# A change to a kernel

A Trainium2 kernel in Tile for eight cores. Each change is traced through the code before it is run; then its result is given, and at the end why.

## The inputs

From the reference program:

~~~python
D_MODEL = 1024
BATCH = 1
SEQ = 2048
DEPTH = 1
DEC_BATCH = 1
DEC_SEQ = 512
PAST_LEN = 128
N_MIXERS = 4
D_FF = 4 * D_MODEL
EPS = 1e-6
POOL_WINDOWS = (2, 4, 8, 16)
N_POOL_GROUPS = len(POOL_WINDOWS)
POOL_GROUP = D_MODEL // N_POOL_GROUPS
CONV_WIDTH = 31
SGU_WIDTH = D_MODEL
SGU_HEADS = 4
SGU_HEAD_DIM = SGU_WIDTH // SGU_HEADS
SGU_CHUNK = 128
FNET_GROUPS = 4
FNET_GROUP = D_MODEL // FNET_GROUPS
N_POOL_LAYERS = (DEPTH - 0 + N_MIXERS - 1) // N_MIXERS
N_CONV_LAYERS = (DEPTH - 1 + N_MIXERS - 1) // N_MIXERS
N_SGU_LAYERS = (DEPTH - 2 + N_MIXERS - 1) // N_MIXERS
N_FNET_LAYERS = (DEPTH - 3 + N_MIXERS - 1) // N_MIXERS
kernel_name = "interleaved_pool_conv_sgu_fourier_encoder"
_drawn_inputs = setup_float32
def setup_float32(seed: int = 0) -> dict:
    key = jax.random.key(0)
    ks = jax.random.split(key, 32)
    D = D_MODEL
    def nrm(k, shape, scale):
        return jax.random.normal(k, shape, jnp.float32) * scale
    def gain(k, shape):
        return 1.0 + 0.05 * jax.random.normal(k, shape, jnp.float32)
    return {
        "x_prompt": nrm(ks[0], (BATCH, SEQ, D), 1.0),
        "x_sample": nrm(ks[1], (DEC_BATCH, DEC_SEQ, D), 1.0),
        "norm_mix_g": gain(ks[2], (DEPTH, D)),
        "norm_mlp_g": gain(ks[3], (DEPTH, D)),
        "w_up": nrm(ks[4], (DEPTH, D, D_FF), D ** -0.5),
        "w_down": nrm(ks[5], (DEPTH, D_FF, D), D_FF ** -0.5),
        "final_norm_g": gain(ks[6], (D,)),
        "pool_w": nrm(ks[7], (N_POOL_LAYERS, N_POOL_GROUPS, POOL_GROUP, POOL_GROUP), POOL_GROUP ** -0.5),
        "pool_scale": gain(ks[8], (N_POOL_LAYERS, D)),
        "conv_w_in": nrm(ks[9], (N_CONV_LAYERS, D, 2 * D), D ** -0.5),
        "conv_b_in": nrm(ks[10], (N_CONV_LAYERS, 2 * D), 0.02),
        "conv_dw": nrm(ks[11], (N_CONV_LAYERS, CONV_WIDTH, D), CONV_WIDTH ** -0.5),
        "conv_dw_b": nrm(ks[12], (N_CONV_LAYERS, D), 0.02),
        "conv_ln_g": gain(ks[13], (N_CONV_LAYERS, D)),
        "conv_ln_b": nrm(ks[14], (N_CONV_LAYERS, D), 0.02),
        "conv_w_out": nrm(ks[15], (N_CONV_LAYERS, D, D), D ** -0.5),
        "conv_b_out": nrm(ks[16], (N_CONV_LAYERS, D), 0.02),
        "sgu_w_in": nrm(ks[17], (N_SGU_LAYERS, D, 2 * SGU_WIDTH), D ** -0.5),
        "sgu_b_in": nrm(ks[18], (N_SGU_LAYERS, 2 * SGU_WIDTH), 0.02),
        "sgu_ln_g": gain(ks[19], (N_SGU_LAYERS, SGU_WIDTH)),
        "sgu_ln_b": nrm(ks[20], (N_SGU_LAYERS, SGU_WIDTH), 0.02),
        "sgu_ws": nrm(ks[21], (N_SGU_LAYERS, SGU_HEADS, SGU_CHUNK, SGU_CHUNK), SGU_CHUNK ** -0.5),
        "sgu_bs": gain(ks[22], (N_SGU_LAYERS, SGU_HEADS, SGU_CHUNK)),
        "sgu_w_out": nrm(ks[23], (N_SGU_LAYERS, SGU_WIDTH, D), SGU_WIDTH ** -0.5),
        "sgu_b_out": nrm(ks[24], (N_SGU_LAYERS, D), 0.02),
        "fnet_w_out": nrm(ks[25], (N_FNET_LAYERS, D, D), D ** -0.5),
        "fnet_b_out": nrm(ks[26], (N_FNET_LAYERS, D), 0.02),
    }
def setup_float32(seed=0):
    import zlib
    import numpy as np
    out = dict(_drawn_inputs(seed))
    spreads = {}
    factors = {}
    for name, (base, spread) in spreads.items():
        noise = np.random.default_rng([zlib.crc32(name.encode()), seed]).standard_normal(out[name].shape)
        drawn = base * np.exp(spread * noise) if base else spread * noise
        out[name] = __import__('jax').numpy.asarray(drawn.astype(out[name].dtype))
    for name, factor in factors.items():
        out[name] = (out[name] * factor).astype(out[name].dtype)
    return out
def setup_inputs():
    return {k: jnp.asarray(v).astype(jnp.bfloat16) for k, v in setup_float32(0).items()}
~~~

## The kernel

This version passes the check below.

~~~python
from contextlib import ExitStack
import ml_dtypes
import numpy as np
import concourse.bass as bass
from concourse import mybir
from concourse.libnrt import PhysicalAddress, get_dma_mask_from_physical, physical_to_logical_core_id
D = 1024
F = 4096
S_P = 2048
S_S = 512
NP_ = 256
NS_ = 64
NT = NP_ + NS_
WINS = (2, 4, 8, 16)
EPS = 1e-6
KT = D // 128
FT = F // 128
ROWS = (128, 128, 112)
REACH = (((0, 136, 0),), ((120, 256, 0),), ((0, 8, 0), (248, 320, 8)))
WID = (136, 136, 80)
BOFF = (0, 4 * WID[0], 4 * (WID[0] + WID[1]))
NBAND = 4 * sum(WID)
TOEP = 144
NSTAT = 4 * TOEP + 128
NEND = 4 * WID[2] + NS_
def input_shard_spec():
    return {}
def _rank0_of(arm):
    first = arm.logical - arm.logical % 8
    for k in range(128):
        if physical_to_logical_core_id(k, arm.node_id_4) == first:
            return PhysicalAddress.from_phys(k, node_id=arm.node_id_4)
    raise AssertionError(first)
def _inside(g, t, lo, hi, win):
    a, b = np.maximum(t - win // 2, lo), np.minimum(t + win // 2, hi)
    return (g >= a) & (g < b), b - a
def _table():
    r, t = np.arange(128)[:, None], np.arange(TOEP)[None] - 8
    stat = [_inside(r, t, -999, 999, win)[0] / win - (r == t) for win in WINS] + [np.eye(128)]
    ends = np.zeros((8, ROWS[2], NEND), np.float32)
    for pid in range(8):
        own = 256 * pid
        rows_s = min(max(64 * pid - 8, 0), S_S - 80) + np.arange(80)[:, None]
        rows_p = np.concatenate([max(own - 8, 0) + np.arange(16), min(own + 248, S_P - 16) + np.arange(16)])[:, None]
        cols_s = 64 * pid + np.arange(64)[None]
        cols_p = own + np.concatenate([np.arange(8), 248 + np.arange(8)])[None]
        mine = (rows_p >= own) & (rows_p < own + 256)
        for w, win in enumerate(WINS):
            o = w * WID[2]
            full, cnt = _inside(rows_s, cols_s, 0, S_S, win)
            ends[pid, :80, o + 16:o + 80] = full / cnt - (rows_s == cols_s)
            full, cnt = _inside(rows_p, cols_p, 0, S_P, win)
            ends[pid, 80:, o:o + 16] = full / cnt - mine * _inside(rows_p, cols_p, -9999, 9999, win)[0] / win
        ends[pid, :80, 4 * WID[2]:] = rows_s == cols_s
    return np.concatenate(stat, 1).astype(ml_dtypes.bfloat16), ends.astype(ml_dtypes.bfloat16)
def kernel(tc, ins, outs):
    nc = tc.nc
    bf, f32 = mybir.dt.bfloat16, mybir.dt.float32
    AF, OP = mybir.ActivationFunctionType, mybir.AluOpType
    ENG = mybir.EngineType
    ts = bass.ts
    stat_np, ends_np = _table()
    stat_t = nc.inline_tensor(stat_np, name="band_table")
    ends_t = nc.inline_tensor(ends_np, name="ends_table")
    x_p, x_s = ins["x_prompt"][0], ins["x_sample"][0]
    w_up = ins["w_up"][0].rearrange("(k p) f -> p k f", p=128)
    w_dn = ins["w_down"][0].rearrange("(k p) d -> p k d", p=128)
    pool_w = ins["pool_w"][0].rearrange("g (c p) e -> p (g c) e", p=128)
    out_p, out_s = outs[0][0], outs[1][0]
    pid = nc.sync.partition_id()
    before = ((pid * 255) // 8) * 8
    after = ((pid * 4077 + 4095) // 128) * 8
    s0 = ((pid * 1004) // 128) * 8
    with ExitStack() as st:
        E = st.enter_context
        c = E(tc.sbuf_pool(name="c", bufs=1))
        wup_pool = E(tc.sbuf_pool(name="wup", bufs=5))
        wk = E(tc.sbuf_pool(name="wk", bufs=3))
        ps = E(tc.psum_pool(name="ps", bufs=8))
        pro = tc.sbuf_pool(name="pro", bufs=1)
        pr = pro.__enter__()
        def bank():
            return ps.tile([128, 512], f32, name="mm")
        pw = pr.tile([128, 8, 256], bf, name="pw")
        gv = pr.tile([24, 128], bf, name="gv")
        scb = pr.tile([128, D], bf, name="scb")
        xt = [pr.tile([128, D], bf, name=f"xt{r}") for r in range(3)]
        stat = pr.tile([128, NSTAT], bf, name="stat")
        ends = pr.tile([ROWS[2], NEND], bf, name="ends")
        nc.scalar.dma_start(out=stat[:], in_=stat_t[:, :])
        for i, n in enumerate(("norm_mix_g", "norm_mlp_g")):
            nc.gpsimd.dma_start(out=gv[8 * i:8 * i + 8], in_=ins[n][0].rearrange("(k p) -> k p", p=128))
        nc.gpsimd.dma_start(out=gv[16:24], in_=ins["final_norm_g"].rearrange("(k p) -> k p", p=128))
        nc.sync.dma_start(out=xt[0][:], in_=x_p[bass.ds(pid * 256, 128), :])
        nc.sync.dma_start(out=xt[1][:], in_=x_p[bass.ds(pid * 256 + 128, 128), :])
        nc.sync.dma_start(out=xt[2][0:80], in_=x_s[bass.ds(s0, 80), :])
        nc.sync.dma_start(out=xt[2][80:96], in_=x_p[bass.ds(before, 16), :])
        nc.sync.dma_start(out=xt[2][96:112], in_=x_p[bass.ds(after, 16), :])
        nc.sync.dma_start(out=ends[:], in_=ends_t[bass.ds(pid, 1)].rearrange("o p n -> (o p) n"))
        nc.sync.dma_start(out=scb[:], in_=ins["pool_scale"][0:1, :].to_broadcast([128, D]))
        for h in range(2):
            nc.sync.dma_start(out=pw[:, ts(h, 4)], in_=pool_w[:, ts(h, 4)])
        wub = []
        wdn = c.tile([128, FT, D], bf, name="wdn")
        def load_up(b):
            t = wup_pool.tile([128, KT, 512], bf, name="wub")
            for h in range(2 if b == 0 else 1):
                ks = slice(4 * h, 4 * h + 4) if b == 0 else slice(0, KT)
                nc.sync.dma_start(out=t[:, ks], in_=w_up[:, ks, ts(b, 512)])
            wub.append(t)
        for b in range(FT // 4):
            load_up(b)
        for h in range(2):
            for b in range(4):
                nc.sync.dma_start(out=wdn[:, ts(b, 8), ts(h, 512)], in_=w_dn[:, ts(b, 8), ts(h, 512)])
        ident = stat[:, 4 * TOEP:4 * TOEP + 128]
        warm = c.tile([128, 512], bf, name="warm")
        nc.vector.memset(warm[:], 1.0)
        ones = warm[:, 0:128]
        epst = c.tile([128, 1], f32, name="epst")
        nc.vector.memset(epst[:], EPS)
        ssq = pr.tile([128, 6], f32, name="ssq")
        nc.vector.memset(ssq[:], 1.0)
        rms = pr.tile([128, 4], f32, name="rms")
        nc.scalar.activation(out=rms[:, 3:4], in_=epst[:], func=AF.Sqrt)
        gcol = c.tile([128, 24], f32, name="gcol")
        pws = pr.tile([128, 8, 256], bf, name="pws")
        diag = c.tile([128, KT, 128], bf, name="diag")
        junk = pr.tile([128, D], bf, name="junk")
        junk2 = pr.tile([128, D], bf, name="junk2")
        s1 = pr.tile([128, 3], f32, name="s1")
        band = pr.tile([128, NBAND], bf, name="band")
        dT = pr.tile([128, KT, NT], bf, name="dT")
        sq2 = pr.tile([128, KT, NT], bf, name="sq2")
        x2g = c.tile([128, KT, NT], bf, name="x2g")
        x2r = c.tile([128, KT, NT], bf, name="x2r")
        a2T = c.tile([128, FT, NT], bf, name="a2T")
        s2b = c.tile([128, NT], f32, name="s2b")
        rms2 = c.tile([128, NT], f32, name="rms2")
        def dve_square(r, part, a, b):
            nc.vector.scalar_tensor_tensor(out=junk2[0:ROWS[r], a:b], in0=xt[r][0:ROWS[r], a:b], scalar=1.0,
                                           in1=xt[r][0:ROWS[r], a:b], op0=OP.mult, op1=OP.mult,
                                           accum_out=ssq[0:ROWS[r], part:part + 1])
        def act_square(r, part, a, b):
            nc.scalar.activation(out=junk[0:ROWS[r], a:b], in_=xt[r][0:ROWS[r], a:b], func=AF.Square,
                                 accum_out=ssq[0:ROWS[r], part:part + 1])
        def scale_band(r):
            n = ROWS[r]
            nc.vector.reciprocal(s1[0:n, r:r + 1], rms[0:n, r:r + 1])
            to = band[0:n, BOFF[r]:BOFF[r] + 4 * WID[r]]
            fr = ends[:, 0:4 * WID[2]]
            if r < 2:
                to = to.rearrange("p (w c) -> p w c", w=4)
                fr = stat[:, 0:4 * TOEP].rearrange("p (w c) -> p w c", w=4)[:, :, 8 - 8 * r:8 - 8 * r + WID[r]]
            nc.vector.tensor_scalar(out=to, in0=fr, scalar1=s1[0:n, r:r + 1], scalar2=None, op0=OP.mult)
        with tc.manual_schedule(engines={ENG.PE, ENG.DVE, ENG.Activation, ENG.Pool}):
            wp = bank()
            def spin(n):
                for i in range(n):
                    nc.tensor.matmul(wp[:], lhsT=ones, rhs=warm[:], start=True, stop=True)
            spin(14)
            def scale_pool(eng, a, n):
                eng.tensor_tensor(
                    out=pws[:, a:a + n].rearrange("p (g c) e -> p g c e", c=2),
                    in0=pw[:, a:a + n].rearrange("p (g c) e -> p g c e", c=2),
                    in1=scb[:, 128 * a:128 * (a + n)].rearrange("p (g c e) -> p g c e", g=n // 2, c=1).to_broadcast([128, n // 2, 2, 256]),
                    op=OP.mult)
            scale_pool(nc.gpsimd, 0, 2)
            px, pd = {}, {}
            def place(e):
                px[e] = bank()
                for r, (a, b) in enumerate(((0, 128), (128, 256), (256, 320))):
                    rhs = ident if r < 2 else ends[0:80, 4 * WID[2]:]
                    n = ROWS[r] if r < 2 else 80
                    nc.tensor.matmul(px[e][:, a:b], lhsT=xt[r][0:n, ts(e, 128)], rhs=rhs,
                                     start=(r == 0), stop=False, skip_group_check=True)
            def root(r):
                n = ROWS[r]
                nc.scalar.activation(out=rms[0:n, r:r + 1], in_=ssq[0:n, r:r + 1], func=AF.Sqrt, scale=1.0 / D, bias=epst[0:n])
            act_square(0, 0, 0, D)
            root(0)
            dve_square(1, 1, 0, D)
            act_square(2, 2, 0, D)
            root(1)
            root(2)
            gps = bank()
            nc.tensor.matmul(gps[:, 0:24], lhsT=gv[:], rhs=ident[0:24, 0:24], start=True, stop=True)
            scale_band(0)
            nc.vector.tensor_copy(gcol[:], gps[:, 0:24])
            scale_band(1)
            scale_band(2)
            scale_pool(nc.vector, 2, 2)
            for g in range(2, 4):
                scale_pool(nc.gpsimd, 2 * g, 2)
            def pooled(k, r):
                for i, (a, b, o) in enumerate(REACH[r]):
                    o += BOFF[r] + (k // 2) * WID[r]
                    nc.tensor.matmul(pd[k][:, a:b], lhsT=xt[r][0:ROWS[r], ts(k, 128)], rhs=band[0:ROWS[r], o:o + b - a],
                                     start=(r == 0), stop=(r == 2 and i == 1), skip_group_check=True)
            def drain_pooled(k):
                if k % 2:
                    nc.scalar.activation(out=dT[:, k], in_=pd[k][:, 0:NT], func=AF.Copy, scale=gcol[:, k:k + 1])
                else:
                    nc.vector.tensor_scalar(out=dT[:, k], in0=pd[k][:, 0:NT], scalar1=gcol[:, k:k + 1], scalar2=None, op0=OP.mult)
            def mix(e):
                g = e // 2
                for cc in range(2):
                    nc.tensor.matmul(px[e][:, 0:NT], lhsT=pws[:, 2 * g + cc, ts(e % 2, 128)], rhs=dT[:, 2 * g + cc],
                                     start=False, stop=(cc == 1), skip_group_check=True)
                nc.scalar.activation(out=x2r[:, e], in_=px[e][:, 0:NT], func=AF.Copy)
                nc.vector.tensor_scalar(out=x2g[:, e], in0=x2r[:, e], scalar1=gcol[:, 8 + e:9 + e], scalar2=None, op0=OP.mult)
                if e % 2:
                    nc.vector.tensor_tensor(out=sq2[:, e], in0=x2r[:, e], in1=x2r[:, e], op=OP.mult)
                else:
                    nc.gpsimd.tensor_tensor(out=sq2[:, e], in0=x2r[:, e], in1=x2r[:, e], op=OP.mult)
            place(0)
            place(1)
            for k in range(6):
                pd[k] = bank()
            for r in range(3):
                for k in range(6):
                    pooled(k, r)
                    if r == 2:
                        drain_pooled(k)
            zz = []
            def up_k(ft, k):
                b = wub[ft // 4]
                nc.tensor.matmul(zz[ft][:, 0:NT], lhsT=b[:, k, ts(ft % 4, 128)], rhs=x2g[:, k], start=(k == 0), stop=(k == KT - 1))
            def more_pooled(k):
                pd[k] = bank()
                for r in range(3):
                    pooled(k, r)
                drain_pooled(k)
            mix(0)
            mix(1)
            more_pooled(6)
            place(2)
            mix(2)
            more_pooled(7)
            place(3)
            mix(3)
            zz.append(bank())
            zz.append(bank())
            for e in range(4, KT):
                place(e)
                for ft in range(2):
                    up_k(ft, e - 4)
                mix(e)
            for k in range(4, KT):
                for ft in range(2):
                    up_k(ft, k)
            for j in range(KT):
                nc.gpsimd.tensor_scalar(out=diag[:, j], in0=ident, scalar1=gcol[:, 16 + j:17 + j], scalar2=None, op0=OP.mult)
            def up_evac(ft):
                t = wk.tile([128, NT], bf, name="relu")
                nc.vector.scalar_tensor_tensor(out=t[:], in0=zz[ft][:, 0:NT], scalar=0.0, in1=s2b[:], op0=OP.max, op1=OP.mult)
                nc.scalar.activation(out=a2T[:, ft], in_=t[:], func=AF.Square)
            def up(ft):
                zz.append(bank())
                for k in range(KT):
                    up_k(ft, k)
            q = bank()
            for e in range(KT):
                nc.tensor.matmul(q[:, 0:NT], lhsT=ones, rhs=sq2[:, e], start=(e == 0), stop=(e == KT - 1))
            nc.scalar.activation(out=rms2[:], in_=q[:, 0:NT], func=AF.Sqrt, scale=1.0 / D, bias=epst[:])
            nc.vector.reciprocal(s2b[:], rms2[:])
            up_evac(0)
            up_evac(1)
            for ft in range(2, FT):
                up(ft)
                up_evac(ft)
            pro.__exit__(None, None, None)
            rvp = E(tc.sbuf_pool(name="rvp", bufs=1, reuse_waits="tile"))
            rv = [rvp.tile([128, 8, D], bf, name="rv0"), rvp.tile([128, 8, D], bf, name="rv1"),
                  rvp.tile([128, 4, D], bf, name="rv2")]
            cc = E(tc.collective(replica_groups=[list(range(8))], shared_outs=[r[:] for r in rv], sems=3))
            def gather(ci, yo):
                for arm in tc.SwitchCoreId([ENG.Pool]):
                    rank = arm.logical % 8
                    if rank == 0:
                        if ci == 0:
                            cc.wait_entry_barrier(synchronizes=[r[:] for r in rv])
                        cc.wait_inc(cc.sems[ci], 3 * 16 + 4 * 8, acquire=[rv[ci][:]])
                        continue
                    to = _rank0_of(arm)
                    dst = rv[ci][:, rank] if ci < 2 else rv[2][64 * (rank % 2):64 * (rank % 2) + 64, rank // 2]
                    cc.remote_dma(dst, yo[:], remote_sem=cc.sems[ci], pid=to.pnc, routing_id=to.rid,
                                  dma_engine_mask=get_dma_mask_from_physical(arm.pa.phys, to.phys))
                first = pid == 0
                if ci < 2:
                    dst = out_p.rearrange("(r c p) d -> c p r d", c=2, p=128)[ci]
                    nc.sync.dma_start(out=dst[:, 0], in_=yo[:], cond=first)
                    nc.sync.dma_start(out=dst[:, 1:8], in_=rv[ci][:, 1:8], cond=first)
                else:
                    dst = out_s.rearrange("(s q) d -> q s d", q=128)
                    nc.sync.dma_start(out=out_s[0:64], in_=yo[:], cond=first)
                    nc.sync.dma_start(out=dst[64:128, 0], in_=rv[2][64:128, 0], cond=first)
                    nc.sync.dma_start(out=dst[:, 1:4], in_=rv[2][:, 1:4], cond=first)
            def down(j, c0, n):
                m = bank()
                for f in range(FT):
                    nc.tensor.matmul(m[:, 0:n], lhsT=wdn[:, f, ts(j, 128)], rhs=a2T[:, f, c0:c0 + n], start=(f == 0), stop=(f == FT - 1))
                u = wk.tile([128, 128], bf, name="u")
                nc.vector.tensor_tensor(out=u[:, 0:n], in0=m[:, 0:n], in1=x2r[:, j, c0:c0 + n], op=OP.add)
                sq = wk.tile([128, 128], bf, name="sq")
                nc.scalar.activation(out=sq[:, 0:n], in_=u[:, 0:n], func=AF.Square)
                return u, sq
            def post(j, n, u, sq, y, ss):
                nc.tensor.matmul(ss[0:n, 0:1], lhsT=sq[:, 0:n], rhs=ones[:, 0:1], start=(j == 0), stop=(j == KT - 1))
                nc.tensor.matmul(y[j // 4][0:n, ts(j % 4, 128)], lhsT=u[:, 0:n], rhs=diag[:, j], start=True, stop=True)
            def finish(ci, n, y, ss, yo):
                r3 = wk.tile([128, 1], f32, name="r3")
                s3 = wk.tile([128, 1], f32, name="s3")
                nc.scalar.activation(out=r3[0:n], in_=ss[0:n, 0:1], func=AF.Sqrt, scale=1.0 / D, bias=epst[0:n])
                nc.vector.reciprocal(s3[0:n], r3[0:n])
                nc.scalar.activation(out=yo[:, 0:512], in_=y[0][0:n], func=AF.Copy, scale=s3[0:n])
                nc.vector.tensor_scalar(out=yo[:, 512:1024], in0=y[1][0:n], scalar1=s3[0:n], scalar2=None, op0=OP.mult)
                gather(ci, yo)
            pend = None
            for ci, (c0, n) in enumerate(((0, 128), (128, 128), (256, 64))):
                y = (bank(), bank())
                ss = bank()
                yo = c.tile([n, D], bf, name=f"yo{ci}")
                for j in range(KT):
                    u, sq = down(j, c0, n)
                    if pend:
                        pend()
                    def pend(a=(j, n, u, sq, y, ss), b=(ci, n, y, ss, yo), last=(j == KT - 1)):
                        post(*a)
                        if last:
                            finish(*b)
            pend()
~~~

## The check

Each version is built for the chip and then run in the instruction-level simulator with its race detector on. The run must end, and the outputs must be finite and agree with the reference within bounds. A version can fail by a data race, a semaphore race, a deadlock, NaN or inf, wrong values, a read of memory that it has not written, or a refusal by the build. The simulator fills memory that was never written with NaN and refuses most reads of bytes that still belong to an earlier tile. Tile gives a tile its slot at its first write; tiles of one tag take their slots in the order in which the code first writes them, while other ready work may be reordered; a deadlock over slots is found when the kernel is built.

## Change 1, to the kernel above

~~~diff
--- before.py
+++ after.py
@@ -15,6 +15,7 @@
 EPS = 1e-6
 KT = D // 128
 FT = F // 128
+DS = D + 2
 ROWS = (128, 128, 112)
 REACH = (((0, 136, 0),), ((120, 256, 0),), ((0, 8, 0), (248, 320, 8)))
 WID = (136, 136, 80)
@@ -271,31 +272,43 @@
                 up_evac(ft)
             pro.__exit__(None, None, None)
             rvp = E(tc.sbuf_pool(name="rvp", bufs=1, reuse_waits="tile"))
-            rv = [rvp.tile([128, 8, D], bf, name="rv0"), rvp.tile([128, 8, D], bf, name="rv1"),
-                  rvp.tile([128, 4, D], bf, name="rv2")]
-            cc = E(tc.collective(replica_groups=[list(range(8))], shared_outs=[r[:] for r in rv], sems=3))
-            def gather(ci, yo):
+            near = [rvp.tile([128, 3, D], bf, name=f"near{i}") for i in range(2)]
+            far = [rvp.tile([128, 4, D], bf, name=f"far{i}") for i in range(2)]
+            near.append(rvp.tile([128, 2, DS], bf, name="near2"))
+            far.append(rvp.tile([128, 2, DS], bf, name="far2"))
+            os_near = rvp.tile([128, 2, D], bf, name="os_near")
+            os_far = rvp.tile([128, 2, D], bf, name="os_far")
+            ysend = rvp.tile([64, DS], bf, name="ysend")
+            nc.gpsimd.memset(near[2][:], 0.0)
+            nc.gpsimd.memset(far[2][:], 0.0)
+            shared = [t[:] for t in near + far]
+            cc = E(tc.collective(replica_groups=[list(range(8))], shared_outs=shared, sems=6))
+            def send(ci, src, a, b, first=False, last=False):
                 for arm in tc.SwitchCoreId([ENG.Pool]):
                     rank = arm.logical % 8
                     if rank == 0:
-                        if ci == 0:
-                            cc.wait_entry_barrier(synchronizes=[r[:] for r in rv])
-                        cc.wait_inc(cc.sems[ci], 3 * 16 + 4 * 8, acquire=[rv[ci][:]])
+                        if first:
+                            cc.wait_entry_barrier(synchronizes=shared)
+                        if last:
+                            times = 3 if ci == 2 else 1
+                            cc.wait_inc(cc.sems[2 * ci], 3 * 16 * times, acquire=[near[ci][:]])
+                            cc.wait_inc(cc.sems[2 * ci + 1], 4 * 8 * times, acquire=[far[ci][:]])
                         continue
                     to = _rank0_of(arm)
-                    dst = rv[ci][:, rank] if ci < 2 else rv[2][64 * (rank % 2):64 * (rank % 2) + 64, rank // 2]
-                    cc.remote_dma(dst, yo[:], remote_sem=cc.sems[ci], pid=to.pnc, routing_id=to.rid,
+                    if ci < 2:
+                        dst = near[ci][:, rank - 1] if rank < 4 else far[ci][:, rank - 4]
+                    else:
+                        half = slice(64 * (rank % 2), 64 * (rank % 2) + 64)
+                        dst = (near if rank < 4 else far)[2][half, rank // 2 % 2, a:b]
+                    cc.remote_dma(dst, src[:, a:b], remote_sem=cc.sems[2 * ci + rank // 4], pid=to.pnc, routing_id=to.rid,
                                   dma_engine_mask=get_dma_mask_from_physical(arm.pa.phys, to.phys))
+            def gather(ci, yo):
+                send(ci, yo, 0, D, first=(ci == 0), last=True)
                 first = pid == 0
-                if ci < 2:
-                    dst = out_p.rearrange("(r c p) d -> c p r d", c=2, p=128)[ci]
-                    nc.sync.dma_start(out=dst[:, 0], in_=yo[:], cond=first)
-                    nc.sync.dma_start(out=dst[:, 1:8], in_=rv[ci][:, 1:8], cond=first)
-                else:
-                    dst = out_s.rearrange("(s q) d -> q s d", q=128)
-                    nc.sync.dma_start(out=out_s[0:64], in_=yo[:], cond=first)
-                    nc.sync.dma_start(out=dst[64:128, 0], in_=rv[2][64:128, 0], cond=first)
-                    nc.sync.dma_start(out=dst[:, 1:4], in_=rv[2][:, 1:4], cond=first)
+                dst = out_p.rearrange("(r c p) d -> c p r d", c=2, p=128)[ci]
+                nc.sync.dma_start(out=dst[:, 0], in_=yo[:], cond=first)
+                nc.sync.dma_start(out=dst[:, 1:4], in_=near[ci][:], cond=first)
+                nc.sync.dma_start(out=dst[:, 4:8], in_=far[ci][:], cond=first)
             def down(j, c0, n):
                 m = bank()
                 for f in range(FT):
@@ -308,25 +321,59 @@
             def post(j, n, u, sq, y, ss):
                 nc.tensor.matmul(ss[0:n, 0:1], lhsT=sq[:, 0:n], rhs=ones[:, 0:1], start=(j == 0), stop=(j == KT - 1))
                 nc.tensor.matmul(y[j // 4][0:n, ts(j % 4, 128)], lhsT=u[:, 0:n], rhs=diag[:, j], start=True, stop=True)
+            def root3(n, ss):
+                r3 = wk.tile([128, 1], f32, name="r3")
+                nc.scalar.activation(out=r3[0:n], in_=ss[0:n, 0:1], func=AF.Sqrt, scale=1.0 / D, bias=epst[0:n])
+                return r3
             def finish(ci, n, y, ss, yo):
-                r3 = wk.tile([128, 1], f32, name="r3")
+                r3 = root3(n, ss)
                 s3 = wk.tile([128, 1], f32, name="s3")
-                nc.scalar.activation(out=r3[0:n], in_=ss[0:n, 0:1], func=AF.Sqrt, scale=1.0 / D, bias=epst[0:n])
                 nc.vector.reciprocal(s3[0:n], r3[0:n])
                 nc.scalar.activation(out=yo[:, 0:512], in_=y[0][0:n], func=AF.Copy, scale=s3[0:n])
                 nc.vector.tensor_scalar(out=yo[:, 512:1024], in0=y[1][0:n], scalar1=s3[0:n], scalar2=None, op0=OP.mult)
                 gather(ci, yo)
+            def scale_rows(eng, to, fr):
+                s3 = fr[:, D:DS].bitcast(f32)
+                if eng is nc.scalar:
+                    eng.activation(out=to, in_=fr[:, 0:D], func=AF.Copy, scale=s3)
+                else:
+                    eng.tensor_scalar(out=to, in0=fr[:, 0:D], scalar1=s3, scalar2=None, op0=OP.mult)
+            def sample_post(j, y, ss):
+                if j == 3:
+                    nc.scalar.activation(out=ysend[:, 0:512], in_=y[0][0:64], func=AF.Copy)
+                    send(2, ysend, 0, 512)
+                elif j == 6:
+                    nc.scalar.activation(out=ysend[:, 512:896], in_=y[1][0:64, 0:384], func=AF.Copy)
+                    send(2, ysend, 512, 896)
+                elif j == 7:
+                    r3 = root3(64, ss)
+                    nc.vector.tensor_copy(ysend[:, 896:D], y[1][0:64, 384:512])
+                    nc.vector.reciprocal(ysend[:, D:DS].bitcast(f32), r3[0:64])
+                    send(2, ysend, 896, DS, last=True)
+                    first = pid == 0
+                    dst = out_s.rearrange("(s q) d -> q s d", q=128)
+                    scale_rows(nc.vector, os_near[0:64, 0], ysend[:])
+                    nc.sync.dma_start(out=dst[0:64, 0], in_=os_near[0:64, 0], cond=first)
+                    scale_rows(nc.vector, os_near[64:128, 0], near[2][64:128, 0])
+                    scale_rows(nc.scalar, os_near[:, 1], near[2][:, 1])
+                    nc.sync.dma_start(out=dst[64:128, 0], in_=os_near[64:128, 0], cond=first)
+                    nc.sync.dma_start(out=dst[:, 1], in_=os_near[:, 1], cond=first)
+                    for i in range(2):
+                        scale_rows(nc.vector, os_far[:, i], far[2][:, i])
+                        nc.sync.dma_start(out=dst[:, 2 + i], in_=os_far[:, i], cond=first)
             pend = None
             for ci, (c0, n) in enumerate(((0, 128), (128, 128), (256, 64))):
                 y = (bank(), bank())
                 ss = bank()
-                yo = c.tile([n, D], bf, name=f"yo{ci}")
+                yo = c.tile([n, D], bf, name=f"yo{ci}") if ci < 2 else None
                 for j in range(KT):
                     u, sq = down(j, c0, n)
                     if pend:
                         pend()
                     def pend(a=(j, n, u, sq, y, ss), b=(ci, n, y, ss, yo), last=(j == KT - 1)):
                         post(*a)
-                        if last:
+                        if b[0] == 2:
+                            sample_post(a[0], a[4], a[5])
+                        elif last:
                             finish(*b)
             pend()
~~~

### Trace

1. Hunks in order.
- `DS = D + 2`: sample row plus two bf16 slots.
- `rv` becomes `near[0..1]` [128,3,D], `far[0..1]` [128,4,D], `near[2]` and `far[2]` [128,2,DS]. New are `os_near`, `os_far`, `ysend` and two Pool memsets; `sems` goes 3 to 6, and `shared` has six tiles.
- `gather` splits into `send` (column range, first/last flags) and prompt-only `gather`, reading `near` and `far`.
- `root3`, `scale_rows`, `sample_post` are new; the sample no longer uses `finish` or `yo2`.
- The closing loop routes `b[0] == 2` to `sample_post`.

2. Does the space fit? In `rvp`, per partition: near 2 x 6144, far 2 x 8192, near2 and far2 2 x 4104, os tiles 2 x 4096, ysend 2052, in all 47124 bytes against 40960. `c` holds about 106100 with `yo2` gone, `wup` 40960, `wk` about 3650. The total is near 197.9 KB against about 212.9 KB usable, a margin above 5 KiB.

3. Are the memsets ordered against the old pool? near2 begins about 28672 bytes into `rvp`, over former `dT`/`sq2` bytes. Their last reader is the `q` group on PE, written before `pro.__exit__`. Pool's earlier work, of which `diag` is the last, depends on nothing later. Memset waits on finished work, so no cycle.

4. Can a remote write land before rank 0's memset? Pool order in rank 0 is memset near2, memset far2, then `cc.wait_entry_barrier(synchronizes=shared)` in the first `send`, and `shared` lists `near[2]` and `far[2]`. The named tiles tie the barrier to the memsets. How other ranks are held is inside the collective and not printed; the call still precedes every rank-0 wait.

5. Prompt indices. Rank 1 writes `near[ci][:, 0]`, rank 3 `near[ci][:, 2]`, rank 4 `far[ci][:, 0]`, rank 7 `far[ci][:, 3]`. The stores put `near` into `dst[:, 1:4]` and `far` into `dst[:, 4:8]`; own rows go to 0. Shapes 3 and 4 agree.

6. Sample indices. Rank 1: half 64:128, index 0, near. Rank 2: 0:64, index 1. Rank 3: 64:128, index 1. Rank 4: `4 // 2 % 2` = 0, lower half of far. Rank 5: upper half, index 0. Ranks 6 and 7: index 1. Output block s is 0 and 1 for near, 2 and 3 for far, which `dst[:, 2 + i]` matches. Only near2[0:64, 0] gets no remote data, and it is not read: `os_near[0:64, 0]` comes from `ysend`.

7. Semaphore counts. `rank // 4` gives 0 for ranks 1 to 3 and 1 for 4 to 7. Prompt: 3*16 = 48 on the even one, 4*8 = 32 on the odd one; the sum is the old 80. Sample: three sends by each rank, 144 and 96, with one wait at the full sum. Could a wait pass on partial arrivals? The Trainium skill's DMA page warns that with two DMAs in flight on one semaphore a partial threshold can be met by the later one. Here the threshold needs every increment, so nothing can substitute. That the 16s belong to ranks 1 to 3 rests on the mask helper, whose code is not printed; the old total fits three 16s and four 8s, matching the near/far split by die.

8. Sample send timing. `pend` for j=3 runs after `down(4)`; `y[0]` then holds columns for j = 0..3, and ACT copies 512 columns before sending 0:512. At j=6, `y[1]` columns 0:384 hold j = 4, 5, 6; sent 512:896. At j=7, DVE copies 384:512 to 896:1024, reciprocal fills 1024:1026, and 896:1026 goes. All 1026 columns are written once, before the send that reads them. Later writes to `ysend` do not overlap columns that earlier remote reads use.

9. PSUM conflicts? ACT reads `y[1]` at j=6, then PE writes `y[1]` columns 384:512 at j=7: same bank. Tile orders any same-bank pair of two engines within one tensor, so PE waits for the copy, and DVE waits for PE. `start=True` at j=7 clears bits, not data, per the Trainium skill's PSUM page, and columns 0:384 have already been taken.

10. Operands. `ysend[:, D:DS].bitcast(f32)` starts at byte 2048. For near2 index 1 it starts at 2052 + 2048 = 4100, a multiple of 4. Two bf16 slots make one fp32. DVE takes an fp32 [P,1] scalar, and ACT takes a pointer scale. DVE operands in `near[2][64:128, 0]` and `os_near[64:128, 0]` start at partition 64 together. The Pool memset is in SBUF only.

11. Unwritten reads on ranks 1 to 7? `scale_rows` runs unconditionally there, on near2 and far2. The memsets make the values and the scalar 0.0, so products are 0, and the stores carry `cond=first`. Without a remote arrival nothing races there.

12. Does rank 0's DVE and ACT read follow arrival? Each wait names `acquire=[near[ci][:]]` or `acquire=[far[ci][:]]` in the arm, and `scale_rows` reads the same tiles later in the program. `acquire` makes Pool the producer, so the readers wait for it.

13. NaN on the way? The fp32 scale travels as two bf16 elements. The low half of an arbitrary mantissa has an all-ones bf16 exponent about once in 256, and 448 rows are sent, so such a pattern is likely. The DMA has one dtype on both sides and copies bytes; no arithmetic reads D:DS as bf16, since `fr[:, 0:D]` stops before it. Only a finite check on copied elements would object, and no printed line shows one. It remains the open risk.

14. Deadlock? Rank 0's Pool waits inside each `last` send; sends by other ranks depend on their own compute and on how the collective holds them at its entry, not on these waits. The first two sample sends leave rank 0's arm empty, with nothing to wait on. DVE and ACT wait for Pool only after all PE work. `r3` is one tag with three slots, as before, and the sample does not allocate `s3`.

15. Values: y is rounded to bf16 unscaled, multiplied by the fp32 scale and rounded again, one extra rounding of relative size 2^-9. Small.

16. Weighing: no certain fault was found. The riskiest new access is rank 0's read of near2 after three sends per rank; `cc.wait_inc(cc.sems[2 * ci], 3 * 16 * times, acquire=[near[ci][:]])` closes it. The fp32 scale carried as bf16 is the main doubt, followed by the rank-to-increment split. A pass is expected.

Verdict before the run: it passes the check (chance of passing: 69 in 100).

### Result

The version produced NaN or inf.

~~~text
concourse.bass_interp.WorkerFailure: Worker process crashed during simulation: 8 (exit code 1)
Worker 8 raised bass_rust.NonfiniteError: ysend_751 has 1 nan elements, 0.01201923076923077%
~~~

## Trying a fix

Step 13 already found this. One NaN at 0.01201923% means 8320 elements, which is 64 rows by 130 columns: `send(2, ysend, 896, DS, last=True)`. The low half of one fp32 reciprocal reads as a bf16 NaN. The scale must travel as finite bf16 numbers.

~~~diff
--- before.py
+++ after.py
@@ -333,6 +333,8 @@
                 nc.vector.tensor_scalar(out=yo[:, 512:1024], in0=y[1][0:n], scalar1=s3[0:n], scalar2=None, op0=OP.mult)
                 gather(ci, yo)
-            def scale_rows(eng, to, fr):
-                s3 = fr[:, D:DS].bitcast(f32)
+            def scale_rows(eng, to, fr, rows=slice(0, 128)):
+                total = wk.tile([128, 1], f32, name="s3")
+                s3 = total[rows]
+                nc.vector.tensor_tensor(out=s3, in0=fr[:, D:D + 1], in1=fr[:, D + 1:DS], op=OP.add)
                 if eng is nc.scalar:
                     eng.activation(out=to, in_=fr[:, 0:D], func=AF.Copy, scale=s3)
@@ -349,11 +351,15 @@
                     r3 = root3(64, ss)
                     nc.vector.tensor_copy(ysend[:, 896:D], y[1][0:64, 384:512])
-                    nc.vector.reciprocal(ysend[:, D:DS].bitcast(f32), r3[0:64])
+                    s3 = wk.tile([128, 1], f32, name="s3")
+                    nc.vector.reciprocal(s3[0:64], r3[0:64])
+                    nc.vector.tensor_copy(ysend[:, D:D + 1], s3[0:64])
+                    nc.vector.scalar_tensor_tensor(out=ysend[:, D + 1:DS], in0=ysend[:, D:D + 1], scalar=-1.0,
+                                                   in1=s3[0:64], op0=OP.mult, op1=OP.add)
                     send(2, ysend, 896, DS, last=True)
                     first = pid == 0
                     dst = out_s.rearrange("(s q) d -> q s d", q=128)
-                    scale_rows(nc.vector, os_near[0:64, 0], ysend[:])
+                    scale_rows(nc.vector, os_near[0:64, 0], ysend[:], slice(0, 64))
                     nc.sync.dma_start(out=dst[0:64, 0], in_=os_near[0:64, 0], cond=first)
-                    scale_rows(nc.vector, os_near[64:128, 0], near[2][64:128, 0])
+                    scale_rows(nc.vector, os_near[64:128, 0], near[2][64:128, 0], slice(64, 128))
                     scale_rows(nc.scalar, os_near[:, 1], near[2][:, 1])
                     nc.sync.dma_start(out=dst[64:128, 0], in_=os_near[64:128, 0], cond=first)
~~~

The two columns now hold the rounded scale and its remainder, both finite bf16 values, and the receiver adds them in fp32, losing about 2^-17. Widths, sends and counts stay the same, and the `s3` tag already has its slots. Operands start on matching partitions. What remains is a fault hidden by the early stop: the 144 and 96 increments, the split by rank, or a race on `near[2]`. Those counts look right, so a pass is likelier than not. Chance of passing: 74 in 100.

The patched version passed the check.

The run confirms that the split scale passes the check; it was not run on a chip. The patch removes what the check refused: no column sent as bf16 holds half of an fp32 number. It gives up the exact fp32 scale, adds two vector instructions before the last send and one vector add to each `scale_rows` call. The cause says that the scale "must travel as finite bf16 numbers"; the same bytes read through an fp32 view would also read as finite.

## Why change 1 failed

The rule comes from the message: the simulator judges the elements of an operand in the dtype of the view through which it is read, also where a DMA only copies them. Before the change every remote DMA sent `yo`, whose columns are real bf16 values, and the scale stayed in an fp32 tile. On a chip the same-dtype DMA would copy the bytes and `scale_rows` would read them back as fp32; only the checker objects.

The trace in hindsight. Step 13 went wrong in its weighing. It left the mechanism as an open risk because "no printed line shows one", meaning a finite check on copied elements. The check as described fails a version by NaN or inf, and the outputs are only one place where it could appear. The step's remark that no arithmetic reads D:DS as bf16 is true, but the source operand of the last send, `src[:, a:b]` with no bitcast, is a bf16 view and covers those columns, and the check judged that operand too. With 448 rows and a rate of 1 in 256, about 1.75 such values were to be expected, so a failure by NaN or inf was the forecast to make.

Steps 12 and 14 are false on another point: `cc.wait_inc` executes nothing by default, so Pool neither waits there nor becomes the producer. Later accesses of the `acquire` buffers wait for the count. Their conclusions on order and deadlock survive this. In step 15 a rounding to bf16 can reach a relative size of 2^-8, not 2^-9, which is still small. The byte sums of step 2 and the counts of step 7 hold.

To carry over. When an fp32 value is packed into a bf16 tile by `bitcast`, look at every DMA or instruction that reads those bytes under the bf16 type, and estimate how often a half of the fp32 reads as NaN or inf.
